# A change to a kernel

A Trainium2 kernel in Tile. Each change is traced through the code before it is run; then its result is given, and at the end why.

## The inputs

From the reference program:

~~~python
D_MODEL = 1024
BATCH = 1
SEQ = 256
DEPTH = 2
CTX_LEN = 256
GRID_W = 64
EPS = 1e-6
N_BRANCH = 4
BRANCH_W = 512
Q_BLOCK = 128
ROPE_BASE = 10000.0
MLA_HEADS = 8
MLA_NOPE = 64
MLA_ROPE = 32
MLA_V = 64
MLA_Q_RANK = 256
MLA_KV_RANK = 128
NA_HEADS = 8
NA_HEAD_DIM = 64
NA_WIN_R = 8
NA_WIN_C = 16
HY_WIDTH = 512
HY_ORDER = 2
HY_SHORT = 3
HY_EMB = 33
HY_FFN = 64
HY_TARGET = 1e-2
HY_FAST_DECAY_PCT = 0.3
HY_SLOW_DECAY_PCT = 1.5
GLA_HEADS = 4
GLA_DK = 64
GLA_DV = 128
GLA_GATE_RANK = 16
GLA_TAU = 16.0
GLA_CHUNK = 64
IN_TOTAL = (MLA_Q_RANK + MLA_KV_RANK + MLA_ROPE + MLA_HEADS * MLA_V
            + 4 * NA_HEADS * NA_HEAD_DIM + (HY_ORDER + 2) * HY_WIDTH
            + 2 * GLA_HEADS * GLA_DK + 2 * GLA_HEADS * GLA_DV + 2 * GLA_GATE_RANK
            + N_BRANCH * D_MODEL)
Z_NAMES = ('mla_z', 'na_z', 'hy_z', 'gla_z')
kernel_name = 'hybrid_parallel_mla_na_hyena_gla'
~~~

The reference program's inputs, by name, type and shape:

~~~text
x: float32 [1, 256, 1024]
c: float32 [1, 1024]
ctx: float32 [1, 256, 1024]
c_ctx: float32 [1024]
ada_w: float32 [2, 1024, 3072]
ada_b: float32 [2, 3072]
pre_g: float32 [2, 1024]
post_g: float32 [2, 1024]
w_in: float32 [2, 1024, 10688]
mla_q_norm: float32 [2, 256]
mla_w_uq: float32 [2, 256, 768]
mla_kv_norm: float32 [2, 128]
mla_w_ukv: float32 [2, 128, 1024]
na_rpb: float32 [2, 8, 15, 31]
hy_conv_w: float32 [2, 3, 1536]
hy_conv_b: float32 [2, 1536]
hy_pe_w1: float32 [2, 33, 64]
hy_pe_b1: float32 [2, 64]
hy_pe_freq: float32 [2, 2, 64]
hy_pe_w2: float32 [2, 64, 64]
hy_pe_b2: float32 [2, 64]
hy_pe_w3: float32 [2, 64, 2048]
hy_skip: float32 [2, 2, 512]
gla_wg2: float32 [2, 2, 16, 256]
gla_bg: float32 [2, 2, 256]
gla_norm: float32 [2, 128]
w_branch: float32 [2, 4, 512, 1024]
w_out: float32 [2, 1024, 1024]
~~~

## The kernel

This version passes the check below. Parts that the changes do not touch are left out, as marked.

~~~python
import math
from contextlib import ExitStack
import numpy as np
import concourse.bass as bass
import concourse.tile as tile
from concourse import mybir
F32 = mybir.dt.float32
F32R = mybir.dt.float32r
U8 = mybir.dt.uint8
AF = mybir.ActivationFunctionType
ALU = mybir.AluOpType
AX = mybir.AxisListType
P = 128
D = 1024
KT = D // P
SEQ = 256
CTX = 256
NTOK = CTX + SEQ
DEPTH = 2
GRID_W = 64
EPS = 1e-6
CHUNK = 64
IN_LAYOUT = (
# ... lines 24 to 26 left out
Z_NAMES = ("mla_z", "na_z", "hy_z", "gla_z")
def _start(name):
    a = 0
    for n, w in IN_LAYOUT:
        if n == name:
            return a
        a += w
    raise KeyError(name)
def _chunks():
    out = {"A": np.concatenate([np.arange(0, 416), np.arange(_start("gla_glr"), _start("gla_glr") + 32)])}
    for name, at in (
        [(z, _start(z)) for z in Z_NAMES]
        + [(f"na_{c}", _start("na_qkv") + 512 * i) for i, c in enumerate("qkv")]
        + [(f"hy_{c}", _start("hy_proj") + 512 * i) for i, c in enumerate(("x1", "x2", "u"))]
        + [("gla_qk", _start("gla_qk")), ("gla_v", _start("gla_v"))]
        + [(f"merge{i}", _start("merge") + 512 * i) for i in range(8)]
    ):
        out[name] = np.arange(at, at + 512)
    return out
CHUNKS = _chunks()
# ... lines 47 to 50 left out
W_TOTAL = _o
PAR = {}
# ... lines 53 to 55 left out
    PAR[_n] = (_o, _w)
    _o += _w
NPAR = _o
# ... lines 59 to 76 left out
    win = np.exp(-t_norm[:, None] * deltas[None, :]).astype(f32)
# ... lines 78 to 96 left out
    same = a // CHUNK == b // CHUNK
    out["causal"] = np.stack([same & (a <= b), same & (a >= b)], axis=1).astype(np.uint8)
    return out
def _layout(x, c, ctx, c_ctx, ada_w, ada_b, pre_g, post_g, w_in, mla_q_norm, mla_w_uq, mla_kv_norm, mla_w_ukv, na_rpb,
            hy_conv_w, hy_conv_b, hy_pe_w1, hy_pe_b1, hy_pe_freq, hy_pe_w2, hy_pe_b2, hy_pe_w3, hy_skip, gla_wg2, gla_bg,
            gla_norm, w_branch, w_out):
    L = DEPTH
    f32 = np.float32
    d = {}
    d["xin"] = np.concatenate([ctx[0], x[0]], axis=0).reshape(4, P, D)
    d["cc"] = np.stack([c[0].reshape(KT, P).T, c_ctx.reshape(KT, P).T], axis=2)
    d["ada_w"] = ada_w
    d["ada_b"] = np.repeat(ada_b.reshape(L, 3, 4, 256), 32, axis=2)
    d["post_g"] = post_g
    wi = []
    for cols in CHUNKS.values():
        n = len(cols)
        wi.append(w_in[:, :, cols].reshape(L, 4, 2, P, n).transpose(0, 1, 3, 2, 4).reshape(L, -1))
    d["w_in"] = np.concatenate(wi, axis=1)
    d["w_branch"] = w_branch.reshape(L, 4, 2, 2, P, 2, 512).transpose(0, 1, 5, 2, 4, 3, 6)
    d["w_out"] = w_out.reshape(L, 4, 2, P, 2, 512).transpose(0, 4, 1, 3, 2, 5)
    par = np.zeros((L, P, NPAR), f32)
    def put(name, a):
        o, w = PAR[name]
        par[:, : a.shape[1], o : o + w] = a
    put("pre_g", pre_g.reshape(L, KT, P).transpose(0, 2, 1))
    put("q_norm", mla_q_norm.reshape(L, 2, P).transpose(0, 2, 1))
    put("kv_norm", mla_kv_norm.reshape(L, 1, P).transpose(0, 2, 1))
# ... lines 125 to 131 left out
    put("f2", hy_pe_freq[:, 1, :, None])
    d["par"] = par
    perm = np.concatenate([np.arange(8, 16), np.arange(0, 8), np.arange(24, 32), np.arange(16, 24)])
    qcols = []
    for h in range(8):
        nope, rot = h * 96 + np.arange(64), h * 96 + 64 + np.arange(32)
        qcols += [nope, rot, rot[perm]] if h % 2 == 0 else [rot, rot[perm], nope]
    d["w_uq"] = mla_w_uq[:, :, np.concatenate(qcols)].reshape(L, 2, P, 1024).transpose(0, 2, 1, 3)
    kv = np.arange(1024).reshape(8, 128)
# ... lines 141 to 144 left out
    dcol = np.clip(jj[None, :] - jj[:, None], -15, 15) + 15
    bias = np.full((L, 8, 4, GRID_W, 4, GRID_W), f32(-1e30))
    for r in range(4):
        for rr in range(4):
            bias[:, :, r, :, rr, :] = np.where(inside, na_rpb[:, :, rr - r + 7][:, :, dcol], f32(-1e30))
    d["na_bias"] = bias.reshape(L, 8, 2, P, 256).transpose(0, 1, 3, 2, 4)
    d["w1"] = hy_pe_w1
    d["w2"] = hy_pe_w2
    d["w3"] = hy_pe_w3
    d["skip"] = hy_skip
    wg = np.zeros((L, 32, 2, 2, P), f32)
    for r in range(2):
# ... lines 157 to 159 left out
TWO_PI = 2.0 * math.pi
PI_C1 = 6.28125
PI_C2 = float(np.float32(TWO_PI - PI_C1))
PI_C3 = float(np.float32(TWO_PI - PI_C1 - PI_C2))
PI_MAX = 3.1415925
MAGIC = 12582912.0
class Block:
    def __init__(self, ctx, tc, dram, out):
        self.tc, self.nc, self.d, self.out = tc, tc.nc, dram, out
        pool = lambda name, bufs, **kw: ctx.enter_context(tc.tile_pool(name=name, bufs=bufs, **kw))
        self.const = pool("const", 1)
        self.small = pool("small", 2)
        self.hp = pool("hp", 1)
        self.mg = pool("mg", 4)
        self.raw = pool("raw", 2)
        self.wp = pool("wp", 5)
        self.gt = pool("gt", 6)
        self.gy = pool("gy", 4)
        self.s = pool("s", 19)
        self.tp = pool("tp", 16)
        self.tiny = pool("tiny", 6)
        self.dr = pool("dr", 1, space=bass.MemoryType.DRAM)
        self.pmm = pool("pmm", 3, space=bass.MemoryType.PSUM)
        self.pa = pool("pa", 2, space=bass.MemoryType.PSUM)
        self.pt = pool("pt", 2, space=bass.MemoryType.PSUM)
        self.py = pool("py", 1, space=bass.MemoryType.PSUM)
        self.n = 0
    def name(self, base):
        self.n += 1
        return f"{base}_{self.n}"
    def S(self, base="s", shape=(P, 512)):
        return self.s.tile(list(shape), F32, tag="s", name=self.name(base))
    def T(self, base="t", shape=(P, 512)):
        return self.tp.tile(list(shape), F32, tag="t", name=self.name(base))
    def t(self, cols, base="tiny"):
        return self.tiny.tile([P, cols], F32, tag=f"t{cols}", name=self.name(base))
    def ps(self, pool, base, shape=(P, 512)):
        return pool.tile(list(shape), F32, tag="ps", name=self.name(base))
    def mul(self, eng, out, a, b):
        eng.tensor_tensor(out=out, in0=a, in1=b, op=ALU.mult)
    def add(self, eng, out, a, b):
        eng.tensor_tensor(out=out, in0=a, in1=b, op=ALU.add)
    def sub(self, eng, out, a, b):
        eng.tensor_tensor(out=out, in0=a, in1=b, op=ALU.subtract)
    def stt(self, out, a, s, b, op0, op1):
        self.nc.vector.scalar_tensor_tensor(out=out, in0=a, scalar=s, in1=b, op0=op0, op1=op1)
    def ts(self, out, a, s1, op0, s2=None, op1=None, eng=None):
        kw = {} if op1 is None else {"op1": op1}
        (eng or self.nc.vector).tensor_scalar(out=out, in0=a, scalar1=s1, scalar2=s2, op0=op0, **kw)
    def mm(self, out, lhsT, rhs, start=True, stop=True, skip=False):
        self.nc.tensor.matmul(out, lhsT, rhs, start=start, stop=stop, skip_group_check=skip)
    def mm3(self, out, l, r, start, stop):
        self.mm(out, l[0], r[0], start=start, stop=False)
        self.mm(out, l[0], r[1], start=False, stop=False)
        self.mm(out, l[1], r[0], start=False, stop=stop)
    def tr(self, out, in_):
        self.nc.tensor.transpose(out, in_, self.ident)
    def rstd(self, ss, cols, scale=1.0):
        nc = self.nc
        m, r = self.t(cols, "ms"), self.t(cols, "rstd")
        nc.gpsimd.tensor_scalar(out=m, in0=ss, scalar1=scale, scalar2=EPS, op0=ALU.mult, op1=ALU.add)
        nc.gpsimd.tensor_tensor(out=r, in0=m, in1=self.mhalf[:, :cols], op=ALU.pow)
        return r
    def split(self, hi, lo, src, lo_eng=None):
        self.nc.scalar.copy(hi, src)
        self.sub(lo_eng or self.nc.vector, lo, src, hi.bitcast(F32))
    def piece(self, src, n):
        nc = self.nc
        raw = self.raw.tile([P, 2, 512], F32, tag="raw", name=self.name("raw"))
        nc.sync.dma_start(raw[:, :, :n], src.rearrange("(p k n) -> p k n", p=P, k=2))
        hi = self.wp.tile([P, 2, 512], F32R, tag="wh", name=self.name("wh"))
        lo = self.wp.tile([P, 2, 512], F32R, tag="wl", name=self.name("wl"))
        nc.scalar.copy(hi[:, :, :n], raw[:, :, :n])
        self.sub(nc.vector, lo[:, :, :n], raw[:, :, :n], hi.bitcast(F32)[:, :, :n])
        return hi, lo
    def chunk(self, l, name):
        n = len(CHUNKS[name])
        size = P * 2 * n
        o = CH_OFF[name]
        return [self.piece(self.d["w_in"][l, o + i * size : o + (i + 1) * size], n) for i in range(4)]
    def hT(self, s, kt, a, b):
        hi, lo = self.h[s]
        return hi[:, kt, a:b], lo[:, kt, a:b]
    def w(self, ws, kt, a, b):
        hi, lo = ws[kt // 2]
        return hi[:, kt % 2, a:b], lo[:, kt % 2, a:b]
    def proj_tok(self, ws, tt, a=0, b=512):
        ps = self.ps(self.pmm, "pj")
        for kt in range(KT):
            self.mm3(ps[:, a:b], self.hT(tt // 2, kt, (tt % 2) * P, (tt % 2 + 1) * P), self.w(ws, kt, a, b), kt == 0, kt == KT - 1)
        return ps
    def proj_chan(self, ws, ct, streams):
        ps = self.ps(self.pmm, "pc")
        for s in streams:
            for kt in range(KT):
                self.mm3(ps[:, s * 256 : s * 256 + 256], self.w(ws, kt, ct * P, ct * P + P), self.hT(s, kt, 0, 256), kt == 0, kt == KT - 1)
        return ps
    def setup(self):
        nc, d = self.nc, self.d
        C = self.const
        self.ident = C.tile([P, P], F32, tag="ident", name="ident")
        nc.sync.dma_start(self.ident, d["ident"])
        cc = C.tile([P, KT, 2], F32, tag="cc", name="cc")
        nc.sync.dma_start(cc, d["cc"])
        self.par = []
        for l in range(DEPTH):
            p = C.tile([P, NPAR], F32, tag=f"par{l}", name=f"par{l}")
            nc.scalar.dma_start(p, d["par"][l])
            self.par.append(p)
        self.mhalf = C.tile([P, 16], F32, tag="mhalf", name="mhalf")
        nc.gpsimd.memset(self.mhalf, -0.5)
        self.ones = C.tile([P, P], F32, tag="ones", name="ones")
        nc.gpsimd.memset(self.ones, 1.0)
        self.sv = C.tile([P, KT, 32], F32, tag="sv", name="sv")
        nc.gpsimd.memset(self.sv, 0.0)
        th = C.tile([P, KT, 2], F32, tag="th", name="th")
        nc.scalar.activation(th, cc, AF.Tanh, scale=0.5)
        self.ts(th, th, 0.5, ALU.mult, 0.5, ALU.add)
        self.mul(nc.vector, self.sv[:, :, 0:2], th, cc)
        self.dft = C.tile([P, 8, P], F32, tag="dft", name="dft")
        nc.scalar.dma_start(self.dft, d["dft"])
        self.scan_mask = C.tile([P, NTOK], F32, tag="scan_mask", name="scan_mask")
        nc.scalar.dma_start(self.scan_mask, d["scan_mask"])
        self.causal = C.tile([P, 2, P], U8, tag="causal", name="causal")
        nc.scalar.dma_start(self.causal, d["causal"])
        self.kr_tab = C.tile([P, 4, 2, 32], F32, tag="kr_tab", name="kr_tab")
        nc.scalar.dma_start(self.kr_tab, d["kr_tab"])
        self.filt = [self.dr.tile([2, 4, P, 512], F32, tag=f"filt{l}", name=f"filt{l}") for l in range(DEPTH)]
        self.gate = [self.dr.tile([2, D], F32, tag=f"gate{l}", name=f"gate{l}") for l in range(DEPTH)]
        self.xres = self.dr.tile([4, P, D], F32, tag="xres", name="xres")
    def pp(self, l, name, i=0, rows=P):
        o, _ = PAR[name]
        return self.par[l][:rows, o + i : o + i + 1]
    def ada_rows(self, l, part, wide):
        nc, d = self.nc, self.d
        ps = self.ps(self.pmm, "ada")
        for kt in range(KT):
            pool, tag = ((self.wp, "wh"), (self.wp, "wl"), (self.raw, "raw"))[kt % 3] if wide else (self.raw, "raw")
            raw = pool.tile([P, D], F32, tag=tag, name=self.name("adaw"))
            nc.sync.dma_start(raw, d["ada_w"][l, kt * P : (kt + 1) * P, part * D : (part + 1) * D])
            for j in range(4):
                self.mm(ps[32 * j : 32 * j + 32, 0:256], self.sv[:, kt, :], raw[:, j * 256 : j * 256 + 256], kt == 0, kt == KT - 1)
        rows, bias = self.T("rows"), self.T("adab")
        nc.scalar.dma_start(bias[:, 0:256], d["ada_b"][l, part])
        self.add(nc.vector, rows[:, 0:256], ps[:, 0:256], bias[:, 0:256])
        return rows
    def ada_scalars(self, l, wide=False):
        nc = self.nc
        ab = self.small.tile([P, 2, 2, KT], F32, tag="ab", name=self.name("ab"))
        for part in range(2):
            rows = self.ada_rows(l, part, wide)
            ps = self.ps(self.pt, "adat")
            for b in range(2):
                self.tr(ps[:, b * P : b * P + P], rows[:, b * P : b * P + P])
            view = ps[:, 0:256].rearrange("p (b j w) -> p j b w", b=2, j=4)
            for v in range(2):
                dst = ab[:, v, part, :].rearrange("p (j b) -> p j b", j=4)
                src = view[:, :, :, v]
                if part == 0:
                    nc.vector.tensor_copy(dst, src)
                else:
                    o, w = PAR["pre_g"]
                    pre = self.par[l][:, o : o + w].rearrange("p (j b) -> p j b", j=4)
                    self.stt(dst, src, 1.0, pre, ALU.add, ALU.mult)
        return ab
    def ada_gate(self, l, streams):
        rows = self.ada_rows(l, 2, False)
        for v in (1 - st for st in streams):
            for j in range(4):
                self.nc.gpsimd.dma_start(self.gate[l][v, j * 256 : j * 256 + 256], rows[32 * j + v : 32 * j + v + 1, 0:256])
    def gates(self, l, streams):
        nc, d = self.nc, self.d
        out = {s: [] for s in streams}
        for half in range(2):
            sl = slice(half * 512, half * 512 + 512)
            pg = self.T("pg")
            nc.gpsimd.dma_start(pg, d["post_g"][l : l + 1, sl].to_broadcast([P, 512]))
            for s in streams:
                g = self.S("gate")
                nc.gpsimd.dma_start(g, self.gate[l][1 - s : 2 - s, sl].to_broadcast([P, 512]))
                self.mul(nc.gpsimd, g, g, pg)
                out[s].append(g)
        return out
    def norm_in(self, s, xt, ab):
        nc = self.nc
        v = 1 - s
        hi = self.hp.tile([P, KT, 256], F32R, tag=f"hh{s}", name=self.name("hh"))
        lo = self.hp.tile([P, KT, 256], F32R, tag=f"hl{s}", name=self.name("hl"))
        xn = []
        for i in range(2):
            ss = self.t(1, "ss")
            a = [self.T("xn"), self.T("xn")]
            ss2 = self.t(2, "ss2")
            for j in range(2):
                nc.scalar.activation(a[j], xt[i][:, j * 512 : j * 512 + 512], AF.Square, accum_out=ss2[:, j : j + 1])
            self.add(nc.vector, ss, ss2[:, 0:1], ss2[:, 1:2])
            r = self.rstd(ss, 1, 1.0 / D)
            for j in range(2):
                self.ts(a[j], xt[i][:, j * 512 : j * 512 + 512], r, ALU.mult)
            xn.append(a)
        for q in range(4):
            ps = self.ps(self.pt, "ht", (P, 2, 256))
            for kk in range(2):
                kt = 2 * q + kk
                for i in range(2):
                    self.tr(ps[:, kk, i * P : i * P + P], xn[i][kt // 4][:, (kt % 4) * P : (kt % 4) * P + P])
            h32 = self.T("h32", (P, 2, 256))
            for kk in range(2):
                kt = 2 * q + kk
                self.ts(h32[:, kk, :], ps[:, kk, :], ab[:, v, 1, kt : kt + 1], ALU.mult, ab[:, v, 0, kt : kt + 1], ALU.add)
            self.split(hi[:, 2 * q : 2 * q + 2, :], lo[:, 2 * q : 2 * q + 2, :], h32)
        return hi, lo
    def sin_of(self, ps, l, bn, fn):
        nc = self.nc
        arg, k, r = (self.S("arg"), self.S("argk"), self.S("argr"))
        arg, k, r = arg[:64, 0:256], k[:64, 0:256], r[:64, 0:256]
        self.ts(arg, ps, self.pp(l, bn, 0, 64), ALU.add, self.pp(l, fn, 0, 64), ALU.mult)
        self.ts(k, arg, 1.0 / TWO_PI, ALU.mult, MAGIC, ALU.add)
        self.ts(k, k, MAGIC, ALU.subtract)
        self.stt(r, k, -PI_C1, arg, ALU.mult, ALU.add)
        self.stt(arg, k, -PI_C2, r, ALU.mult, ALU.add)
        self.stt(r, k, -PI_C3, arg, ALU.mult, ALU.add)
        self.ts(r, r, PI_MAX, ALU.min, -PI_MAX, ALU.max)
        nc.scalar.activation(arg, r, AF.Sin)
        return arg
    def filter_mlp(self, l):
        nc, d = self.nc, self.d
        pos = self.S("pos")
        nc.scalar.dma_start(pos[:33, 0:256], d["pos"])
        w = self.S("w12")
        nc.scalar.dma_start(w[:33, 0:64], d["w1"][l])
        nc.scalar.dma_start(w[:64, 64:128], d["w2"][l])
        ps = self.ps(self.pa, "f1")
        self.mm(ps[:64, 0:256], w[:33, 0:64], pos[:33, 0:256])
        a1 = self.sin_of(ps[:64, 0:256], l, "b1", "f1")
        ps = self.ps(self.pa, "f2")
        self.mm(ps[:64, 0:256], w[:64, 64:128], a1)
        a2 = self.sin_of(ps[:64, 0:256], l, "b2", "f2")
        keep = self.const.tile([64, 256], F32, tag=f"a2_{l}", name=f"a2_{l}")
        nc.vector.tensor_copy(keep, a2)
        return keep
    def filters(self, l, a2):
        nc, d = self.nc, self.d
        a2v = a2.rearrange("p (j e) -> p e j", e=2)
        win = [self.S("win"), self.S("win")]
        nc.scalar.dma_start(win[0], d["window"][0])
        nc.scalar.dma_start(win[1], d["window"][1])
        for n in range(2):
            f = {}
            for dr in range(2):
                w3 = self.S("w3")
                col = (n * 2 + dr) * 512
                nc.scalar.dma_start(w3[:64, :], d["w3"][l, :, col : col + 512])
                for e in range(2):
                    ps = self.ps(self.pa, "f3")
                    self.mm(ps, a2v[:, e, :], w3[:64, :])
                    f[dr, e] = self.S("filt")
                    self.mul(nc.vector, f[dr, e], ps, win[e])
            tot = self.ps(self.pt, "fsum")
            for i, key in enumerate(f):
                ab = self.S("fabs")
                nc.scalar.activation(ab, f[key], AF.Abs)
                self.mm(tot, self.ones, ab, i == 0, i == 3)
            rn = self.S("rn")
            self.ts(rn, tot, EPS, ALU.add)
            nc.vector.reciprocal(rn, rn)
            skip = self.S("skip")
            nc.scalar.dma_start(skip[:1, :], d["skip"][l, n : n + 1, :])
            nc.vector.memset(f[1, 0][:1, :], 0.0)
            for e in range(2):
                for dr in range(2):
                    self.mul(nc.vector, f[dr, e], f[dr, e], rn)
                if e == 0:
                    self.add(nc.vector, f[0, 0][:1, :], f[0, 0][:1, :], skip[:1, :])
                sm = self.S("fsm")
                self.add(nc.vector, sm, f[0, e], f[1, e])
                self.sub(nc.vector, f[0, e], f[0, e], f[1, e])
                f[1, e] = sm
            for im in range(2):
                src = (lambda e: f[1, e]) if im == 0 else (lambda e: f[0, e])
                po = self.ps(self.pa, "ho")
                self.mm(po, self.dft[:, 2 + im, :], src(1))
                pe = self.ps(self.pa, "he")
                self.mm(pe, self.dft[:, im, :], src(0))
                ho = self.S("ho")
                nc.scalar.copy(ho, po)
                a, b = self.S("ha"), self.S("hb")
                self.add(nc.vector, a, pe, ho)
                self.sub(nc.vector, b, pe, ho)
                nc.scalar.dma_start(self.filt[l][n, im], a)
                nc.scalar.dma_start(self.filt[l][n, 2 + im], b)
    def zgate(self, l, name, outs):
        nc = self.nc
        ws = self.chunk(l, name)
        g = []
        lo = outs[0] * 256
        for ct in range(4):
            ps = self.proj_chan(ws, ct, outs)
            t, z = self.S("zt"), self.S("zg")
            nc.scalar.activation(t[:, lo:], ps[:, lo:], AF.Tanh, scale=0.5)
            self.stt(z[:, lo:], t[:, lo:], 1.0, ps[:, lo:], ALU.add, ALU.mult)
            g.append(z)
        return g
    def ytiles(self):
        return (
            [self.gy.tile([P, 512], F32R, tag="gh", name=self.name("gh")) for _ in range(4)],
            [self.gy.tile([P, 512], F32R, tag="gl", name=self.name("gl")) for _ in range(4)],
        )
    def softmax(self, ps, nk, pt_out):
        nc = self.nc
        mx, sm, rs = self.t(1, "mx"), self.t(1, "sm"), self.t(1, "rs")
        nc.vector.tensor_reduce(out=mx, in_=ps[:, :nk], axis=AX.X, op=ALU.max, negate=True)
        p = self.T("p")
        nc.scalar.activation(p[:, :nk], ps[:, :nk], AF.Exp, bias=mx, scale=1.0, accum_out=sm)
        nc.vector.reciprocal(rs, sm)
        self.ts(p[:, :nk], p[:, :nk], rs, ALU.mult)
        nb = nk // P
        pt = self.ps(self.pt, "pt", (P, 4, P))
        for b in range(nb):
            self.tr(pt[:, b, :], p[:, b * P : b * P + P])
        for b in range(0, nb, 2):
            nc.scalar.copy(pt_out[b // 2], pt[:, b : b + 2, :])
    def attention(self, outs, qk, v, bias, ys, g, ct):
        nc = self.nc
        for s in outs:
            nk = 256 if s == 0 else 512
            nb = nk // P
            pts = []
            for h in range(2):
                pt = [self.T("pt", (P, 2, 256)) for _ in range(nb // 2)]
                for i in range(2):
                    ps = self.ps(self.pa, "sc")
                    q, k = qk(h, s * 256 + i * P, nk)
                    self.mm(ps[:, :nk], q, k)
                    if s == 1 and bias is not None:
                        self.add(nc.vector, ps[:, 256:512], ps[:, 256:512], bias[h][:, i, :])
                    self.softmax(ps, nk, [t[:, :, i * P : i * P + P] for t in pt])
                pts.append(pt)
            py = self.ps(self.py, "y")
            for b in range(nb):
                for h in range(2):
                    self.mm(py[64 * h : 64 * h + 64, 0:256], v[b][:, ct * P + 64 * h : ct * P + 64 * h + 64], pts[h][b // 2][:, b % 2, :],
                            b == 0, b == nb - 1)
            self.gated(ys, g, ct, py[:, 0:256], slice(s * 256, s * 256 + 256))
    def gated(self, ys, g, ct, src, sl):
        nc = self.nc
        y = self.T("y32")
        self.mul(nc.vector, y[:, sl], src, g[ct][:, sl])
        self.split(ys[0][ct][:, sl], ys[1][ct][:, sl], y[:, sl], nc.gpsimd)
    def mla_latents(self, l, outs):
        nc = self.nc
        ws = self.chunk(l, "A")
        full = 0 in outs
        self.cqT = [self.S("cqT"), self.S("cqT")]
        self.ckvT, self.rotT = self.S("ckvT"), self.S("rotT")
        self.glrT = self.S("glrT")
        xts = []
        pg = self.ps(self.pa, "glrp")
        for s in (0, 1):
            pts = {b: self.ps(self.pt if b < 2 else self.pa if b == 2 else self.py, "lat") for b in ((0, 1, 2, 3) if s in outs else (2, 3))}
            for i in range(2):
                tt = 2 * s + i
                c0 = 0 if s in outs else 256
                ps = self.proj_tok(ws, tt, c0, 448)
                xt = self.T("xt")
                ss = self.t(2, "lss")
                nc.gpsimd.memset(ss, 1.0)
                junk = self.T("junk")
                if s in outs:
                    nc.scalar.activation(junk[:, 0:256], ps[:, 0:256], AF.Square, scale=1.0 / 16, accum_out=ss[:, 0:1])
                nc.scalar.activation(junk[:, 256:384], ps[:, 256:384], AF.Square, scale=128 ** -0.5, accum_out=ss[:, 1:2])
                r = self.rstd(ss, 2)
                if s in outs:
                    self.ts(xt[:, 0:256], ps[:, 0:256], r[:, 0:1], ALU.mult)
                self.ts(xt[:, 256:384], ps[:, 256:384], r[:, 1:2], ALU.mult)
                kr = self.T("kr")
                nc.vector.tensor_copy(kr[:, 0:64], ps[:, 384:448])
                if s == 1:
                    v4 = lambda a: a.rearrange("p (h s e) -> p h s e", h=2, s=2)
                    self.mul(nc.gpsimd, kr[:, 64:96], kr[:, 0:32], self.kr_tab[:, tt, 0, :])
                    self.mul(nc.gpsimd, v4(kr[:, 96:128]), v4(kr[:, 0:32])[:, :, ::-1, :], v4(self.kr_tab[:, tt, 1, :]))
                    self.add(nc.gpsimd, kr[:, 0:32], kr[:, 64:96], kr[:, 96:128])
                nc.gpsimd.tensor_copy(xt[:, 384:512].rearrange("p (r e) -> p r e", r=4), kr[:, 0:32].unsqueeze(1).to_broadcast([P, 4, 32]))
                for b in pts:
                    self.tr(pts[b][:, i * P : i * P + P], xt[:, b * P : b * P + P])
                self.tr(pg[:32, tt * P : tt * P + P], kr[:, 32:64])
            sl = slice(s * 256, s * 256 + 256)
            for b, p in pts.items():
                if b < 2:
                    self.ts(self.cqT[b][:, sl], p[:, 0:256], self.pp(l, "q_norm", b), ALU.mult)
                elif b == 2:
                    self.ts(self.ckvT[:, sl], p[:, 0:256], self.pp(l, "kv_norm"), ALU.mult)
                else:
                    nc.scalar.copy(self.rotT[:, sl], p[:, 0:256])
        nc.scalar.copy(self.glrT[:32, :], pg[:32, :])
# ... lines 555 to 587 left out
    def na(self, l, outs, g, ys):
# ... lines 589 to 606 left out
        for ct in range(4):
# ... lines 608 to 615 left out
            self.attention(outs, lambda h, t0, nk: (qs[ct][h][:, t0 : t0 + P], k[:, 0:nk]), v, bias, ys, g, ct)
    def short_conv(self, l, which, ps, ct, outs, keep=False):
        nc = self.nc
        lo = outs[0] * 256
        i = which * 4 + ct
        y = (self.S if keep else self.T)("cv")
        nc.scalar.activation(y[:, lo:], ps[:, lo:], AF.Identity, scale=self.pp(l, "conv_w", 12 + i), bias=self.pp(l, "conv_b", i))
        pv = ps[:, lo:].rearrange("p (s t) -> p s t", t=256)
        yv = y[:, lo:].rearrange("p (s t) -> p s t", t=256)
        self.stt(yv[:, :, 1:256], pv[:, :, 0:255], self.pp(l, "conv_w", i), yv[:, :, 1:256], ALU.mult, ALU.add)
        self.stt(yv[:, :, 0:255], pv[:, :, 1:256], self.pp(l, "conv_w", 24 + i), yv[:, :, 0:255], ALU.mult, ALU.add)
        return y
# ... lines 628 to 641 left out
    def hyena(self, l, outs, g, ys):
# ... lines 643 to 652 left out
        for n in range(2):
            H = []
# ... lines 655 to 748 left out
    def gla_core(self, l, outs, qkv, la):
        q, k, v = qkv
        o = {tt: self.S("glao") for tt in range(2 * outs[0], 4)}
        for p in range(2):
            for r in range(2):
                self.gla_dir(p, r, outs, la[p, r], q[p], k[p], v, o)
        return o
    def gla_finish(self, l, outs, o, g, ys):
        nc = self.nc
        lo = outs[0] * 256
        ss = {}
        for tt in o:
            sq, ss[tt] = self.T("osq"), self.t(4, "oss")
            nc.scalar.activation(sq, o[tt], AF.Square)
            nc.vector.tensor_reduce(out=ss[tt], in_=sq.rearrange("p (h e) -> p h e", h=4), axis=AX.X, op=ALU.add)
        for tt in o:
            rs = self.rstd(ss[tt], 4, 1.0 / P)
            ov = o[tt].rearrange("p (h e) -> p h e", h=4)
            self.mul(nc.vector, ov, ov, rs.unsqueeze(2).to_broadcast([P, 4, P]))
        for h in range(4):
            ps = self.ps(self.pt, "ot")
            for tt in o:
                self.tr(ps[:, tt * P : tt * P + P], o[tt][:, h * P : h * P + P])
            y = self.T("y32")
            self.stt(y[:, lo:], ps[:, lo:], self.pp(l, "gla_norm"), g[h][:, lo:], ALU.mult, ALU.mult)
            self.split(ys[0][h][:, lo:], ys[1][h][:, lo:], y[:, lo:], nc.gpsimd)
    def gla_dir(self, p, r, outs, la, q, k, v, o):
# ... lines 776 to 805 left out
        ps = self.ps(self.pt, "ktp", (P, 4, P))
# ... lines 807 to 811 left out
        for c in order[:-1]:
            rows = slice(64 * (c % 2), 64 * (c % 2) + 64)
            for h in range(2):
                self.mm(kv[c % 2][64 * h : 64 * h + 64, (c // 2) * P : (c // 2) * P + P], kT[rows, c // 2, h * 64 : h * 64 + 64],
                        v[c // 2][rows, (2 * p + h) * P : (2 * p + h) * P + P])
        st = {}
        u = None
        sbufs = [self.T("st", (P, 4, P)), self.T("st", (P, 4, P))]
        ut = self.T("ut", (P, 4, P))
        for n, c in enumerate(order[:-1]):
            src = kv[c % 2][:, (c // 2) * P : (c // 2) * P + P]
            un = ut[:, n % 4, :]
            if u is None:
                nc.vector.tensor_copy(un, src)
            else:
                self.stt(un, u, f[:, order[n - 1] : order[n - 1] + 1], src, ALU.mult, ALU.add)
            u = un
            nxt = order[n + 1]
            if nxt // 4 in outs:
                s_ = sbufs[(n + 1) // 4][:, (n + 1) % 4, :]
                self.ts(s_, u, f[:, c : c + 1], ALU.mult, eng=nc.gpsimd)
                st[nxt] = s_
        for s in outs:
            at = self.T("at", (P, 2, 2, P))
            nc.gpsimd.memset(at, 0.0)
            ps = self.ps(self.pa, "atp", (P, 2, 2, P))
            for i in range(2):
                tt = 2 * s + i
                for h in range(2):
                    self.mm(ps[:, i, h, :], kt_[:, tt * P : tt * P + P], qp[h][:, tt * P : tt * P + P])
            nc.vector.copy_predicated(at.rearrange("p i h t -> p (i h) t"), self.causal[:, r, :].unsqueeze(1).to_broadcast([P, 4, P]),
                                      ps.rearrange("p i h t -> p (i h) t"))
            po = self.ps(self.py, "go", (P, 2, 2, P))
            for i in range(2):
                tt = 2 * s + i
                for h in range(2):
                    self.mm(po[:, i, h, :], at[:, i, h, :], v[tt][:, (2 * p + h) * P : (2 * p + h) * P + P], i == 0 and h == 0, False, skip=True)
            for i in range(2):
                tt = 2 * s + i
                for cc in range(2):
                    c = 2 * tt + cc
                    if c not in st:
                        continue
                    for h in range(2):
                        self.mm(po[64 * cc : 64 * cc + 64, i, h, :], qp[h][:, c * CHUNK : c * CHUNK + CHUNK], st[c], False, True, skip=True)
            for i in range(2):
                dst = o[2 * s + i][:, 2 * p * P : 2 * p * P + 2 * P]
                src = po[:, i].rearrange("p h t -> p (h t)")
                if r == 0:
                    nc.scalar.copy(dst, src)
                else:
                    self.add(nc.vector, dst, dst, src)
    def merge_gates(self, l, i, half, outs):
        ws = self.chunk(l, f"merge{2 * i + half}")
        gates = {}
        for tt in (2 * s + j for s in outs for j in range(2)):
            ps = self.proj_tok(ws, tt)
            gates[tt] = self.gt.tile([P, 512], F32, tag="gt", name=self.name("gt"))
            self.nc.scalar.activation(gates[tt], ps, AF.Tanh, scale=0.5)
        return gates
    def merge(self, l, i, half, gates, ys, merged):
        nc, d = self.nc, self.d
        wb = [self.piece(d["w_branch"][l, i, half, j].rearrange("p k n -> (p k n)"), 512) for j in range(2)]
        for tt in gates:
            ps = self.ps(self.pmm, "br")
            for kt in range(4):
                sl = slice(tt * P, tt * P + P)
                self.mm3(ps, (ys[0][kt][:, sl], ys[1][kt][:, sl]), self.w(wb, kt, 0, 512), kt == 0, kt == 3)
            dst = merged[tt][:, half * 512 : half * 512 + 512]
            if self.first:
                self.stt(dst, gates[tt], 1.0, ps, ALU.add, ALU.mult)
            else:
                self.stt(gates[tt], gates[tt], 1.0, ps, ALU.add, ALU.mult)
                self.add(nc.gpsimd, dst, dst, gates[tt])
    def merge_all(self, l, i, outs, ys, merged):
        g = [self.merge_gates(l, i, half, outs) for half in range(2)]
        for half in range(2):
            self.merge(l, i, half, g[half], ys, merged)
        self.first = False
    def project_out(self, l, outs, merged):
        nc, d = self.nc, self.d
        mT = {}
        for s in outs:
            hi = self.hp.tile([P, KT, 256], F32R, tag=f"hh{s}", name=self.name("mh"))
            lo = self.hp.tile([P, KT, 256], F32R, tag=f"hl{s}", name=self.name("ml"))
            for i in range(2):
                for q in range(2):
                    ps = self.ps(self.pt, "mt", (P, 4, P))
                    for kk in range(4):
                        kt = 4 * q + kk
                        self.tr(ps[:, kk, :], merged[2 * s + i][:, kt * P : kt * P + P])
                    hv, lv = hi[:, 4 * q : 4 * q + 4, i * P : i * P + P], lo[:, 4 * q : 4 * q + 4, i * P : i * P + P]
                    nc.scalar.activation(hv, ps, AF.Copy, scale=0.25)
                    self.stt(lv, ps, 0.25, hv.bitcast(F32), ALU.mult, ALU.subtract)
            mT[s] = (hi, lo)
        tts = [2 * s + j for s in outs for j in range(2)]
        o = {tt: self.mg.tile([P, D], F32, tag="mg", name=self.name("o")) for tt in tts}
        ss = {tt: self.t(2, "pss") for tt in tts}
        for half in range(2):
            wo = [self.piece(d["w_out"][l, half, j].rearrange("p k n -> (p k n)"), 512) for j in range(4)]
            for tt in tts:
                ps = self.ps(self.pmm, "wo")
                hi, lo = mT[tt // 2]
                sl = slice((tt % 2) * P, (tt % 2) * P + P)
                for kt in range(KT):
                    self.mm3(ps, (hi[:, kt, sl], lo[:, kt, sl]), self.w(wo, kt, 0, 512), kt == 0, kt == KT - 1)
                junk = self.T("junk")
                nc.scalar.activation(junk, ps, AF.Square, accum_out=ss[tt][:, half : half + 1])
                nc.vector.tensor_copy(o[tt][:, half * 512 : half * 512 + 512], ps)
        return o, ss
    def residual(self, l, tt, o, ss, gate):
        nc, d = self.nc, self.d
        s1 = self.t(1, "ss")
        self.add(nc.vector, s1, ss[:, 0:1], ss[:, 1:2])
        r = self.rstd(s1, 1, 1.0 / D)
        for half in range(2):
            sl = slice(half * 512, half * 512 + 512)
            x = self.T("x")
            nc.gpsimd.dma_start(x, (d["xin"] if l == 0 else self.xres)[tt][:, sl])
            self.stt(o[:, sl], o[:, sl], r, gate[half], ALU.mult, ALU.mult)
            self.add(nc.gpsimd, o[:, sl], o[:, sl], x)
        return o
    def run(self):
        nc, d = self.nc, self.d
        self.setup()
        a2 = [self.filter_mlp(l) for l in range(DEPTH)]
        xt = []
        for tt in range(4):
            t = self.mg.tile([P, D], F32, tag="mg", name=self.name("x0"))
            nc.scalar.dma_start(t, d["xin"][tt])
            xt.append(t)
        ab = [self.ada_scalars(0, True)]
        for l in range(DEPTH):
            outs = (0, 1) if l < DEPTH - 1 else (1,)
            self.h = [self.norm_in(s, xt[2 * s : 2 * s + 2], ab[l]) for s in range(2)]
            self.mla_latents(l, outs)
            if l == 0:
                self.filters(0, a2[0])
            merged = {}
            self.first = True
            gz = self.zgate(l, "mla_z", outs)
            ys = self.ytiles()
            self.mla(l, outs, gz, ys)
            qkv = self.gla_in(l, outs)
            for s in outs:
                for j in range(2):
                    merged[2 * s + j] = self.mg.tile([P, D], F32, tag="mg", name=self.name("merged"))
            la = self.gla_gates(l)
            self.merge_all(l, 0, outs, ys, merged)
            o = self.gla_core(l, outs, qkv, la)
            gz = self.zgate(l, "gla_z", outs)
            ys = self.ytiles()
            self.gla_finish(l, outs, o, gz, ys)
            if l == 0:
                ab.append(self.ada_scalars(1))
            self.merge_all(l, 3, outs, ys, merged)
            self.ada_gate(l, outs)
            gz = self.zgate(l, "hy_z", outs)
            ys = self.ytiles()
            self.hyena(l, outs, gz, ys)
            if l == 0:
                self.filters(1, a2[1])
            self.merge_all(l, 2, outs, ys, merged)
            gz = self.zgate(l, "na_z", outs)
            ys = self.ytiles()
            self.na(l, outs, gz, ys)
            self.merge_all(l, 1, outs, ys, merged)
            gate = self.gates(l, outs)
            o, ss = self.project_out(l, outs, merged)
            xt = []
            for s in outs:
                for j in range(2):
                    tt = 2 * s + j
                    x = self.residual(l, tt, o[tt], ss[tt], gate[s])
                    if l == DEPTH - 1:
                        nc.sync.dma_start(self.out[j], x)
                    elif s == 1:
                        nc.gpsimd.dma_start(self.xres[tt], x)
                    xt.append(x)
def build(tc, dram, out):
    with ExitStack() as ctx:
        Block(ctx, tc, dram, out).run()
def kernel(**inputs):
    import concourse.bacc as bacc
    from concourse.bass_utils import run_bass_kernel_spmd
    nc = bacc.Bacc("TRN2", target_bir_lowering=False, num_devices=1)
    arrays = {f"in_{k}": v for k, v in {**_layout(**{k: np.asarray(v) for k, v in inputs.items()}), **_constants()}.items()}
    aps = {k[3:]: nc.dram_tensor(k, v.shape, mybir.dt.from_np(v.dtype), kind="ExternalInput").ap() for k, v in arrays.items()}
    out = nc.dram_tensor("out_0", (2, P, D), F32, kind="ExternalOutput").ap()
    with tile.TileContext(nc) as tc:
        build(tc, aps, out)
    r = run_bass_kernel_spmd(nc, [arrays], core_ids=[0])
    return r.results[0]["out_0"].reshape(1, SEQ, D)
~~~

## The check

Each version is built for the chip and then run in the instruction-level simulator with its race detector on. The run must end, and the outputs must be finite and agree with the reference within bounds. A version can fail by a data race, a semaphore race, a deadlock, NaN or inf, wrong values, a read of memory that it has not written, or a refusal by the build. The simulator fills memory that was never written with NaN and refuses most reads of bytes that still belong to an earlier tile. Tile gives a tile its slot at its first write; tiles of one tag take their slots in the order in which the code first writes them, while other ready work may be reordered; a deadlock over slots is found when the kernel is built.

## Change 1, to the kernel above

~~~diff
--- before.py
+++ after.py
@@ -168,7 +168,7 @@
         self.tc, self.nc, self.d, self.out = tc, tc.nc, dram, out
         pool = lambda name, bufs, **kw: ctx.enter_context(tc.tile_pool(name=name, bufs=bufs, **kw))
         self.const = pool("const", 1)
-        self.small = pool("small", 2)
+        self.small = pool("small", 1)
         self.hp = pool("hp", 1)
         self.mg = pool("mg", 4)
         self.raw = pool("raw", 2)
@@ -184,6 +184,8 @@
         self.pt = pool("pt", 2, space=bass.MemoryType.PSUM)
         self.py = pool("py", 1, space=bass.MemoryType.PSUM)
         self.n = 0
+        self.queue = []
+        self.ab = [self.small.tile([P, 2, 2, KT], F32, tag=f"ab{l}", name=f"ab{l}") for l in range(DEPTH)]
     def name(self, base):
         self.n += 1
         return f"{base}_{self.n}"
@@ -231,6 +233,7 @@
         lo = self.wp.tile([P, 2, 512], F32R, tag="wl", name=self.name("wl"))
         nc.scalar.copy(hi[:, :, :n], raw[:, :, :n])
         self.sub(nc.vector, lo[:, :, :n], raw[:, :, :n], hi.bitcast(F32)[:, :, :n])
+        self.step()
         return hi, lo
     def chunk(self, l, name):
         n = len(CHUNKS[name])
@@ -290,7 +293,7 @@
     def pp(self, l, name, i=0, rows=P):
         o, _ = PAR[name]
         return self.par[l][:rows, o + i : o + i + 1]
-    def ada_rows(self, l, part, wide):
+    def ada_rows(self, l, part, wide=False):
         nc, d = self.nc, self.d
         ps = self.ps(self.pmm, "ada")
         for kt in range(KT):
@@ -299,34 +302,40 @@
             nc.sync.dma_start(raw, d["ada_w"][l, kt * P : (kt + 1) * P, part * D : (part + 1) * D])
             for j in range(4):
                 self.mm(ps[32 * j : 32 * j + 32, 0:256], self.sv[:, kt, :], raw[:, j * 256 : j * 256 + 256], kt == 0, kt == KT - 1)
+            if kt < KT - 1:
+                yield
         rows, bias = self.T("rows"), self.T("adab")
-        nc.scalar.dma_start(bias[:, 0:256], d["ada_b"][l, part])
+        nc.gpsimd.dma_start(bias[:, 0:256], d["ada_b"][l, part])
         self.add(nc.vector, rows[:, 0:256], ps[:, 0:256], bias[:, 0:256])
-        return rows
-    def ada_scalars(self, l, wide=False):
-        nc = self.nc
-        ab = self.small.tile([P, 2, 2, KT], F32, tag="ab", name=self.name("ab"))
-        for part in range(2):
-            rows = self.ada_rows(l, part, wide)
-            ps = self.ps(self.pt, "adat")
-            for b in range(2):
-                self.tr(ps[:, b * P : b * P + P], rows[:, b * P : b * P + P])
-            view = ps[:, 0:256].rearrange("p (b j w) -> p j b w", b=2, j=4)
+        if part == 2:
             for v in range(2):
-                dst = ab[:, v, part, :].rearrange("p (j b) -> p j b", j=4)
-                src = view[:, :, :, v]
-                if part == 0:
-                    nc.vector.tensor_copy(dst, src)
-                else:
-                    o, w = PAR["pre_g"]
-                    pre = self.par[l][:, o : o + w].rearrange("p (j b) -> p j b", j=4)
-                    self.stt(dst, src, 1.0, pre, ALU.add, ALU.mult)
-        return ab
-    def ada_gate(self, l, streams):
-        rows = self.ada_rows(l, 2, False)
-        for v in (1 - st for st in streams):
-            for j in range(4):
-                self.nc.gpsimd.dma_start(self.gate[l][v, j * 256 : j * 256 + 256], rows[32 * j + v : 32 * j + v + 1, 0:256])
+                for j in range(4):
+                    nc.gpsimd.dma_start(self.gate[l][v, j * 256 : j * 256 + 256], rows[32 * j + v : 32 * j + v + 1, 0:256])
+            yield
+            return
+        ps = self.ps(self.pt, "adat")
+        for b in range(2):
+            self.tr(ps[:, b * P : b * P + P], rows[:, b * P : b * P + P])
+        view = ps[:, 0:256].rearrange("p (b j w) -> p j b w", b=2, j=4)
+        for v in range(2):
+            dst = self.ab[l][:, v, part, :].rearrange("p (j b) -> p j b", j=4)
+            src = view[:, :, :, v]
+            if part == 0:
+                nc.vector.tensor_copy(dst, src)
+            else:
+                o, w = PAR["pre_g"]
+                pre = self.par[l][:, o : o + w].rearrange("p (j b) -> p j b", j=4)
+                self.stt(dst, src, 1.0, pre, ALU.add, ALU.mult)
+        yield
+    def later(self, *gens):
+        self.queue = [*self.queue, *gens]
+    def step(self):
+        while self.queue:
+            try:
+                next(self.queue[0])
+                return
+            except StopIteration:
+                self.queue.pop(0)
     def gates(self, l, streams):
         nc, d = self.nc, self.d
         out = {s: [] for s in streams}
@@ -385,10 +394,10 @@
     def filter_mlp(self, l):
         nc, d = self.nc, self.d
         pos = self.S("pos")
-        nc.scalar.dma_start(pos[:33, 0:256], d["pos"])
+        nc.gpsimd.dma_start(pos[:33, 0:256], d["pos"])
         w = self.S("w12")
-        nc.scalar.dma_start(w[:33, 0:64], d["w1"][l])
-        nc.scalar.dma_start(w[:64, 64:128], d["w2"][l])
+        nc.gpsimd.dma_start(w[:33, 0:64], d["w1"][l])
+        nc.gpsimd.dma_start(w[:64, 64:128], d["w2"][l])
         ps = self.ps(self.pa, "f1")
         self.mm(ps[:64, 0:256], w[:33, 0:64], pos[:33, 0:256])
         a1 = self.sin_of(ps[:64, 0:256], l, "b1", "f1")
@@ -402,14 +411,14 @@
         nc, d = self.nc, self.d
         a2v = a2.rearrange("p (j e) -> p e j", e=2)
         win = [self.S("win"), self.S("win")]
-        nc.scalar.dma_start(win[0], d["window"][0])
-        nc.scalar.dma_start(win[1], d["window"][1])
+        nc.gpsimd.dma_start(win[0], d["window"][0])
+        nc.gpsimd.dma_start(win[1], d["window"][1])
         for n in range(2):
             f = {}
             for dr in range(2):
                 w3 = self.S("w3")
                 col = (n * 2 + dr) * 512
-                nc.scalar.dma_start(w3[:64, :], d["w3"][l, :, col : col + 512])
+                nc.gpsimd.dma_start(w3[:64, :], d["w3"][l, :, col : col + 512])
                 for e in range(2):
                     ps = self.ps(self.pa, "f3")
                     self.mm(ps, a2v[:, e, :], w3[:64, :])
@@ -424,7 +433,7 @@
             self.ts(rn, tot, EPS, ALU.add)
             nc.vector.reciprocal(rn, rn)
             skip = self.S("skip")
-            nc.scalar.dma_start(skip[:1, :], d["skip"][l, n : n + 1, :])
+            nc.gpsimd.dma_start(skip[:1, :], d["skip"][l, n : n + 1, :])
             nc.vector.memset(f[1, 0][:1, :], 0.0)
             for e in range(2):
                 for dr in range(2):
@@ -446,8 +455,8 @@
                 a, b = self.S("ha"), self.S("hb")
                 self.add(nc.vector, a, pe, ho)
                 self.sub(nc.vector, b, pe, ho)
-                nc.scalar.dma_start(self.filt[l][n, im], a)
-                nc.scalar.dma_start(self.filt[l][n, 2 + im], b)
+                nc.gpsimd.dma_start(self.filt[l][n, im], a)
+                nc.gpsimd.dma_start(self.filt[l][n, 2 + im], b)
     def zgate(self, l, name, outs):
         nc = self.nc
         ws = self.chunk(l, name)
@@ -940,13 +949,16 @@
             t = self.mg.tile([P, D], F32, tag="mg", name=self.name("x0"))
             nc.scalar.dma_start(t, d["xin"][tt])
             xt.append(t)
-        ab = [self.ada_scalars(0, True)]
+        self.filters(0, a2[0])
+        for part in range(2):
+            for _ in self.ada_rows(0, part, True):
+                pass
         for l in range(DEPTH):
             outs = (0, 1) if l < DEPTH - 1 else (1,)
-            self.h = [self.norm_in(s, xt[2 * s : 2 * s + 2], ab[l]) for s in range(2)]
+            self.h = [self.norm_in(s, xt[2 * s : 2 * s + 2], self.ab[l]) for s in range(2)]
             self.mla_latents(l, outs)
-            if l == 0:
-                self.filters(0, a2[0])
+            if l == 1:
+                self.filters(1, a2[1])
             merged = {}
             self.first = True
             gz = self.zgate(l, "mla_z", outs)
@@ -963,14 +975,11 @@
             ys = self.ytiles()
             self.gla_finish(l, outs, o, gz, ys)
             if l == 0:
-                ab.append(self.ada_scalars(1))
+                self.later(*(self.ada_rows(ll, part) for ll, part in ((0, 2), (1, 0), (1, 1), (1, 2))))
             self.merge_all(l, 3, outs, ys, merged)
-            self.ada_gate(l, outs)
             gz = self.zgate(l, "hy_z", outs)
             ys = self.ytiles()
             self.hyena(l, outs, gz, ys)
-            if l == 0:
-                self.filters(1, a2[1])
             self.merge_all(l, 2, outs, ys, merged)
             gz = self.zgate(l, "na_z", outs)
             ys = self.ytiles()
@@ -979,6 +988,8 @@
             gate = self.gates(l, outs)
             o, ss = self.project_out(l, outs, merged)
             xt = []
+            if l + 1 < DEPTH:
+                assert not self.queue
             for s in outs:
                 for j in range(2):
                     tt = 2 * s + j
~~~

### Trace

1. The hunks in order.
- `small` bufs 2→1.
- `__init__`: `self.queue`; `self.ab`, two tiles [128,2,2,8] fp32, tags `ab0`, `ab1`.
- `piece`: calls `self.step()` after the hi/lo split; touches tags `raw` (2 slots), `wh`, `wl` (5 each).
- `ada_rows` becomes a generator: 7 yields in the kt loop, one at the end; it holds a `pmm` tile "ada" (tag `ps`, 3 banks) across yields. The bias DMA moves to gpsimd. `ada_scalars` and `ada_gate` fold in; part 2 writes `gate[l][0..1]`.
- `later`, `step` added.
- `filter_mlp`, `filters`: DMAs move from scalar to gpsimd (tags `s`, DRAM `filt`).
- `run`: `filters(0)` moves before the ada parts; `filters(1)` moves to layer 1 after `mla_latents`; four generators are queued after `gla_finish` in layer 0; `assert not self.queue` added.

2. `ab` tiles. Each tag has one tile, so bufs=1 gives each its slot. `ab0` is written by the two drained generators before `norm_in` of layer 0. `ab1` needs generators (1,0) and (1,1) to finish; counted next.

3. Step count. One generator gives 7+1 = 8 yields. Global steps 1-8 serve (0,2), 9-16 (1,0), 17-24 (1,1), 25-32 (1,2). A finished generator is popped only on the following `step`, so emptying the queue takes 33 calls.
Pieces after `later`:
- `merge_all(l,3)`: 4+4 in `merge_gates`, 2+2 in `merge`: steps 1-12.
- `zgate("hy_z")`: 13-16.
- `hyena`: the lines that load `hy_x1/x2/u` are left out.
- `merge_all(2)` 12, `zgate("na_z")` 4, `merge_all(1)` 12, `project_out` 8.
The printed lines alone give 12+4+12+4+12 = 44 before `gates`, above 33. The assert holds, and `gate[0]`, `gate[1]` and `ab1` are all written in program order before `gates(0)` and layer 1's `norm_in`.

4. Tag `raw`, 2 slots. Order of first writes: piece raw, ada raw, piece raw, and so on. The piece raw is read by `nc.scalar.copy(hi...)` and `self.sub(... lo ...)`, issued before `step`; the ada raw by four matmuls issued at once. The shape [128,1024] fp32 is 4096 bytes, equal to [128,2,512]. A piece raw releases only once `hi` and `lo` have slots, and an ada raw only once "ada" has a `pmm` bank, so those tags decide whether a cycle forms.

5. Tags `wh`/`wl`, 5 slots. `merge_gates` half 0 takes tiles 1-4, read by `proj_tok` for tt 0..3. Half 1 takes 5-8; tile 6 needs tile 1 free, so half 0's projections must be complete. Those projections stand earlier in the code than piece 5. Each needs a `pmm` bank, so the next step follows `pmm`.

6. Tag `ps` of `pmm`, 3 banks, with "ada" holding one.
- Generator (0,2): first written at step 1 (piece 1 of gates half 0), released by `self.add(nc.vector, rows..., ps...)` at step 8 (piece 4 of half 1). Between them come pj tiles tt 0..3 of half 0, on 2 banks. Each is released by `activation(gates[tt], ps, AF.Tanh)`, which needs a `gt` slot.
- The add at step 8 needs ada raw kt=7, hence piece raws 5-8, hence `wh` tiles 6-8, hence half 0's projections; these need only the two banks and `gt` tiles 1-4 of 6. This closes.

7. Tag `gt`, 6 slots, where `merge_all` makes 8 gates. Half 1's pj tiles tt 0,1 get gt5, gt6. Tiles tt 2,3 (pj6, pj7) wait for gt7, gt8, which need gt1, gt2 released. gt1 is released in `merge(half 0)` by `self.stt(gates[tt], gates[tt], 1.0, ps, ...)` and `self.add(nc.gpsimd, dst, dst, gates[tt])`, after "br" for tt 0 has a bank.
In the passing code pj6 and pj7 hold two banks, the third goes to br0, br0 frees gt1, and pj6 drains. The margin is exactly one bank.

8. The same point after the change. `merge(l,3,0)` begins with `wb = [self.piece(...) for j in range(2)]`, which are steps 9 and 10. Step 9 pops (0,2) and starts (1,0): `ps = self.ps(self.pmm, "ada")`, and its kt=0 matmuls are written before any "br" matmul. The order of first writes in the tag is:
ada(0,2), pj0-3, pj4, pj5, pj6, pj7, ada(1,0), br0, ...
- ada(0,2) releases at step 8's add; pj4 and pj5 release through gt5 and gt6.
- pj6, pj7 and ada(1,0) then hold all 3 banks.
- pj6 waits for gt7, which waits for gt1, which waits for br0, which waits for a bank.
- Can ada(1,0) release first? Its add is emitted at step 16, the fourth piece of `zgate("hy_z")`, and needs kt 0..7. The ada raws for kt 1..7 alternate with piece raws of steps 10-16, so those pieces need `wh` slots. Half 1's four `wh` tiles are read last by pj7's matmuls, and pj7 has a bank, so they free. From there: `wb` half 0 takes 2 tiles, `wb` half 1 takes 2, hy_z piece 1 takes the fifth. The `wb` tiles are read only by "br" matmuls, which have no bank.
- Piece 14 (hy_z 2) gets a raw slot, but its `nc.scalar.copy(hi...)` finds no `wh` slot and keeps that raw. The ada raw of step 14 (kt=5) uses the other slot and releases. Piece 15's raw takes it and is stuck the same way. The ada raw of step 15 (kt=6) has no slot.
So ada(1,0) never reaches kt=7 and never releases. The cycle br0 → bank → pj6 → gt7 → gt1 → br0 stays closed, even allowing reordering of other ready work, because br0 cannot be first written before ada(1,0).

9. PSUM flags. "ada" is its own live tile and keeps its own bank. The Trainium skill, PSUM — Partial Sum Buffer, states that `first_mm` clears bits only in the bank holding the output, so interleaved groups in other banks leave its sum alone.

10. Queue moves. All moved DMAs are fp32 to fp32 between DRAM and SBUF, with no transpose and no PSUM operand; the Trainium skill, DMA: Bandwidth & Descriptors, ties only the plain transpose to HWDGE. They are legal on gpsimd, and the tile dependencies still order them.

11. `filters` moves. `filters(0)` reads `a2[0]`, `dft` and `ones`, all written in `setup` and `filter_mlp` earlier. `filters(1)` now runs with the five `S` tiles of `mla_latents` live, the count that `filters(0)` met at that position before, and it writes `filt[1]` ahead of layer 1's `hyena`, whose reading lines are left out. Tag `t` gains `rows` and `adab`, both read within the step that makes them.

12. Weighing. No bad operand, unwritten read or failed assert appears in the printed lines. The slot cycle of step 8 follows from the first-write order in tag `ps` of `pmm` with 3 banks, 6 `gt` slots, 5 `wh` slots and 2 `raw` slots, and it holds on every schedule. Slot deadlocks are found at build, so it is met before anything runs. The forecast is a deadlock in `merge_all(0, 3, ...)`.

Verdict before the run: it deadlocks (chance of passing: 6 in 100).

### Result

The version deadlocked.

~~~text
DeadlockException: Deadlock detected!
Tile gt_818_3630 (needed by I-3631, InstActivation from kernel.py::879) is waiting for a slot of tag 'gt' of pool 'gt' (bufs=6); all of that tag's slots are held by gt_788_3408, gt_790_3435, gt_792_3462, gt_794_3489, gt_814_3576, gt_816_3603.
Tile br_830_3684 (needed by I-3685, InstMatmult from kernel.py::212) is waiting for a slot of tag 'ps' of pool 'pmm' (bufs=3); all of that tag's slots are held by ada_824_3665, pj_817_3605, pj_819_3632.
Tile wh_851_3842 (needed by I-3844, InstTensorCopy from kernel.py::234) is waiting for a slot of tag 'wh' of pool 'wp' (bufs=5); all of that tag's slots are held by wh_822_3661, wh_827_3674, wh_835_3746, wh_839_3758, wh_847_3830.
Tile adaw_857_3858 (needed by I-3859, InstDMACopy from kernel.py::302) is waiting for a slot of tag 'raw' of pool 'raw' (bufs=2); all of that tag's slots are held by raw_850_3840, raw_854_3852.
If the tiles on a line above must be live at the same time, raise bufs= for their tag or give some of them another tag.
  line 1012, in kernel: with tile.TileContext(nc) as tc:
~~~

## Trying a fix

Step 8 found this fault: ada_824 holds the bank of `pmm` that br_830 needs, beside pj_817 and pj_819, while gt_818 waits on six held `gt` slots; the `wh` and `raw` lines are its tail. Merging each half before gating the next removes the early fourth pair of gates.

~~~diff
--- before.py
+++ after.py
@@ -894,7 +894,7 @@
                 self.add(nc.gpsimd, dst, dst, gates[tt])
     def merge_all(self, l, i, outs, ys, merged):
-        g = [self.merge_gates(l, i, half, outs) for half in range(2)]
         for half in range(2):
-            self.merge(l, i, half, g[half], ys, merged)
+            g = self.merge_gates(l, i, half, outs)
+            self.merge(l, i, half, g, ys, merged)
         self.first = False
     def project_out(self, l, outs, merged):
~~~

At most four gates are now live against six slots, and every release that a later gate needs stands earlier in the code. One "ada" plus one pj or br fits three banks. The step count stays twelve per `merge_all`, and no space is added. The main risk is in left-out lines of `hyena` and `na`, where a step may meet full `pmm`, `pt` or `t` tags; that seems moderate. Chance of passing: 84 in 100.

The patched version passed the check.

The pass confirms that merging each half first breaks the slot cycle, though the patched version was not run on a chip. It cures the fault and keeps the spread steps. "At most four gates are now live" is true only in code order: half 1 may fill the other two slots early. The `wh` and `raw` lines are more than a tail: they keep ada_824 from its last inputs, so it cannot release its bank, and they wait in turn on br_830. Given up is half 1's projections taking banks before half 0's "br" tiles.

## Why change 1 failed

The deciding rule is the check's: tiles of one tag are first written in code order, so a tile that waits for a slot also holds back every later tile of its tag. Before the change, "ada" was filled and read within one call, so it held no bank across `merge_all`, and the third bank stayed free for "br".

On a chip. The build stops while the instructions are being ordered, so no program exists and nothing reaches a chip.

The trace in hindsight. The forecast was right. Steps 7 and 8 decided it, and the message confirms all four waits, down to the ada raw of kt=6.

Step 6, "hence `wh` tiles 6-8", is false: only tiles 6 and 7 are needed, since piece 8's raw may stay stuck while the kt=7 ada raw takes the other slot. Step 8 overstates in the same way where it says that the pieces of steps 10-16 need `wh` slots, since piece 16 need not have one, and its "read only by" passes over the `self.sub` in `piece`, which also reads `hi`. Step 5's "must be complete" is too strong, since tile 1 holds only kt 0 and 1. None of these slips changes the cycle. Step 11, "Tag `t` gains `rows` and `adab`", is false: the passing `ada_rows` already had `self.T("rows"), self.T("adab")`.

Step 3's counts, 33 and 44, hold without `hyena`. Step 11 rested on the left-out `hyena` reads of `filt`, and closed the `S` count by comparison with the earlier code. The deadlock tests neither; the patched version keeps both moves of `filters` and passes.

To carry over. When a change spreads an accumulation across yields so that its PSUM tile stays live through other work, list the first writes of that pool tag in code order and count the banks left where tiles already wait on another tag. Then check that the held tile's own inputs can get their slots without the tile it blocks.
